# A change to a kernel

A Trainium2 kernel in Tile. Each change is traced through the code before it is run; then its result is given, and at the end why.

## The inputs

From the reference program:

~~~python
D_MODEL = 2048
BATCH = 1
SEQ = 256
DEPTH = 1
DEC_BATCH = 8
DEC_SEQ = 4
PAST_LEN = 2048
PAGE_SIZE = 128
N_MEM = 256
EPS = 1e-6
D_INNER = D_MODEL
SSD_HEAD_DIM = 64
SSD_HEADS = D_INNER // SSD_HEAD_DIM
D_STATE = 128
N_GROUPS = 4
HEADS_PER_GROUP = SSD_HEADS // N_GROUPS
SSD_CONV = 4
CONV_DIM = D_INNER + 2 * N_GROUPS * D_STATE
SSD_CHUNK = 128
GLA_HEADS = 4
GLA_KEY_DIM = D_MODEL // 2
GLA_VAL_DIM = D_MODEL
GLA_HEAD_K = GLA_KEY_DIM // GLA_HEADS
GLA_HEAD_V = GLA_VAL_DIM // GLA_HEADS
GATE_RANK = 16
GATE_TAU = 16.0
GLA_CHUNK = 64
CROSS_HEADS = 4
CROSS_HEAD_DIM = D_MODEL // CROSS_HEADS
FFN_DIM = 5632
FFN_CONV = 3
IN_SIZES = (D_INNER, CONV_DIM, SSD_HEADS, GLA_KEY_DIM, GLA_KEY_DIM, GLA_VAL_DIM, GLA_VAL_DIM, GATE_RANK, D_MODEL, D_MODEL)
IN_DIM = D_INNER + CONV_DIM + SSD_HEADS + 2 * GLA_KEY_DIM + 2 * GLA_VAL_DIM + GATE_RANK + 2 * D_MODEL
kernel_name = "hybrid_ssd_gla_memx_convffn_step"
~~~

The reference program's inputs, by name, type and shape:

~~~text
x_prompt: float32 [1, 256, 2048]
x_sample: float32 [8, 4, 2048]
cache_mem_k: float32 [8, 256, 4, 512]
cache_mem_v: float32 [8, 256, 4, 512]
state_ssd_conv: float32 [8, 3, 3072]
state_ssd: float32 [8, 32, 64, 128]
state_gla: float32 [8, 4, 256, 512]
state_ffn_conv: float32 [8, 2, 11264]
mem_prompt: float32 [1, 256, 2048]
norm_mix: float32 [2048]
w_in: float32 [2048, 15408]
ssd_conv_w: float32 [4, 3072]
ssd_conv_b: float32 [3072]
ssd_dt_bias: float32 [32]
ssd_A_log: float32 [32]
ssd_D: float32 [32]
ssd_norm: float32 [2048]
w_ssd_out: float32 [2048, 2048]
w_gla_gate: float32 [16, 1024]
b_gla_gate: float32 [1024]
gla_norm: float32 [512]
w_gla_out: float32 [2048, 2048]
w_mix_out: float32 [2048, 2048]
norm_cross: float32 [2048]
norm_mem: float32 [2048]
w_cq: float32 [2048, 2048]
w_ck: float32 [2048, 2048]
w_cv: float32 [2048, 2048]
w_co: float32 [2048, 2048]
norm_ffn: float32 [2048]
w_up: float32 [2048, 11264]
ffn_conv_w: float32 [3, 11264]
ffn_conv_b: float32 [11264]
w_down: float32 [5632, 2048]
norm_final: float32 [2048]
~~~

## The kernel

This version passes the check below. Parts that the changes do not touch are left out, as marked.

~~~python
from contextlib import ExitStack
import concourse.bass as bass
import concourse.tile as tile
from concourse import mybir
from concourse._compat import with_exitstack
from concourse.masks import make_identity
F32 = mybir.dt.float32
F32R = mybir.dt.float32r
I32 = mybir.dt.int32
ACT = mybir.ActivationFunctionType
ALU = mybir.AluOpType
AX = mybir.AxisListType
PSUM = bass.MemoryType.PSUM
P = 128
D = 2048
KT = D // P
SEQ = 256
NB = 8
NL = 4
NS = NB * NL
T = SEQ + NS
# ... lines 22 to 28 left out
RB = 3
# ... lines 30 to 34 left out
def hybrid_step(ctx: ExitStack, tc: tile.TileContext, I: dict, O: list):
    nc = tc.nc
    (y_p, y_s, o_pconv, o_pssd, o_pgla, o_pffn, o_pmk, o_pmv, o_sconv, o_sssd, o_sgla, o_sffn) = O
    V, S, G = nc.vector, nc.scalar, nc.gpsimd
    MM, TR = nc.tensor.matmul, nc.tensor.transpose
    def pool(name, bufs=1, **kw):
        return tc.tile_pool(name=name, bufs=bufs, reuse_waits="tile", **kw)
    const = ctx.enter_context(pool("const"))
    wp = ctx.enter_context(pool("wp"))
    big = ctx.enter_context(pool("big"))
    dram = ctx.enter_context(tc.tile_pool(name="dram", bufs=1, space=bass.MemoryType.DRAM))
    ps = ctx.enter_context(tc.tile_pool(name="ps", bufs=1, space=PSUM))
    def acc_tile():
        return ps.tile([P, 512], F32, tag="acc", bufs=4, name="acc")
    def mm_tile():
        return ps.tile([P, 512], F32, tag="mm", bufs=3, name="mm")
# ... lines 51 to 53 left out
    make_identity(nc, ident)
    ones = const.tile([P, P], F32, name="ones")
    V.memset(ones, 1.0)
# ... lines 57 to 63 stand in the diff
        V.tensor_tensor(fold4, fold4, ident[:, q * NS:(q + 1) * NS], ALU.add)
    vcol = const.tile([P, 116], F32, name="vcol")
    scw = const.tile([P, 96], F32, name="scw")
# ... lines 67 to 69 left out
    dcol = const.tile([P, KT], F32, name="dcol")
    dtb = const.tile([32, 1], F32, name="dtb")
    alog = const.tile([32, 1], F32, name="alog")
# ... lines 73 to 87 stand in the diff
        while late:
            late.pop(0)()
    def proj_w(load, ncol, X, nk, cons, N=T):
        nt = (ncol + P - 1) // P
        accs = [acc_tile() for _ in range(nt)]
        for k0 in range(0, nk, 4):
            kn = min(4, nk - k0)
            raw = load(k0, kn)
            for s0 in range(0, kn, 2):
                hi, lo = wsplit(raw[:, s0:s0 + 2, :])
                for j in range(nt):
                    m = min(P, ncol - j * P)
                    a = accs[j][0:m, 0:N]
                    cs = slice(j * P, j * P + m)
# ... lines 102 to 113 left out
    def proj(w, c0, ncol, X, nk, cons, row0=0):
        def load(k0, kn):
            return wload(w[row0 + k0 * P:row0 + (k0 + kn) * P, c0:c0 + ncol].rearrange("(k p) n -> p k n", p=P))
        return proj_w(load, ncol, X, nk, cons)
    def run(*gens):
        for g in gens:
            for _ in g:
                pass
# ... lines 122 to 124 left out
    def weave(main, bg, n_main, n_bg):
        done = 0
        for i, _ in enumerate(main):
            while done < (i + 1) * n_bg // n_main:
                if next(bg, STOP) is STOP:
                    break
                done += 1
        run(bg)
    def split_from(hi, lo, src, scale):
        S.activation(hi, src, ACT.Identity, scale=scale)
        V.scalar_tensor_tensor(lo, src, scale, hi, ALU.mult, ALU.subtract)
    def split(hi, lo, src):
        S.copy(hi, src)
        V.tensor_tensor(lo, src, hi, ALU.subtract)
    def diag(blk, src):
        f = blk.rearrange("p b t -> p (b t)")
        V.tensor_copy(bass.AP(f.tensor, f.offset, [list(f.ap[0]), [NS + NL, NB], [1, NL]]),
                      src.rearrange("p (b l) -> p b l", l=NL))
# ... lines 143 to 146 left out
    def halves(alloc, name):
        ts = [alloc(f"{name}{i}") for i in range(2)]
        def at(k, n=None):
            t, o = ts[k // 8], k % 8
            if n is None:
                return t[:, o, :], t[:, 8 + o, :]
            return t[:, o:o + n, :], t[:, 8 + o:8 + o + n, :]
# ... lines 154 to 159 stand in the diff
        S.activation(r, r, ACT.Exp, scale=-0.5)
        return r
    p1_cm = pool("p1")
    p1 = p1_cm.__enter__()
    causal = p1.tile([P, P], F32, name="causal")
    G.affine_select(causal, ones, pattern=[[1, P]], compare_op=ALU.is_ge, fill=0.0, base=0, channel_multiplier=-1)
# ... lines 166 to 168 left out
    bsel = p1.tile([NS, NB, NL], F32, name="bsel")
    G.affine_select(bsel, ones[0:NS, 0:NS], pattern=[[-4, NB], [0, NL]], compare_op=ALU.is_ge, fill=0.0, base=0,
                    channel_multiplier=1)
    G.affine_select(bsel, bsel, pattern=[[4, NB], [0, NL]], compare_op=ALU.is_ge, fill=0.0, base=3, channel_multiplier=-1)
# ... lines 173 to 201 left out
    mg_d = dram.tile([P, KT, T], F32, name="mg_d")
    x_d = dram.tile([P, KT, T], F32, name="x_d")
    h_d = dram.tile([P, KT, T], F32, name="h_d")
    X = halves(bigr, "xn")
    with pool("p0") as p0:
# ... lines 207 to 212 left out
        G.affine_select(smask, causal[0:NS, 0:NS], pattern=[[-4, NB], [0, NL]], compare_op=ALU.is_ge, fill=0.0, base=0,
# ... lines 214 to 216 left out
        gm_f = p0.tile([P, P], F32, name="gm_f")
        G.affine_select(gm_f, causal, pattern=[[-64, 2], [0, 64]], compare_op=ALU.is_ge, fill=0.0, base=0,
                        channel_multiplier=1)
# ... lines 220 to 230 stand in the diff
            for i in range(2):
                TR(a[:, i * P:(i + 1) * P], mt[:, i, k * P:(k + 1) * P], ident)
            split_from(mn_hi[:, k, :], mn_lo[:, k, :], a[:, 0:SEQ], gmem[:, k:k + 1])
        mss = p0.tile([P, 2, 4], F32, name="mss")
# ... lines 235 to 248 stand in the diff
                        yield wsplit(raw[:, k:k + 1, :])
            accs = [acc_tile() for _ in range(2)]
            ws = feed()
            ready = [next(ws) for _ in range(3)] if prep is not None else []
            for kk in range(KT):
                w_ = next(ws, None)
                if w_ is not None:
                    ready.append(w_)
                hi, lo = ready.pop(0)
                for m in range(2):
                    ms_ = slice(m * P, (m + 1) * P)
                    MM(accs[m], mn_hi[:, kk, ms_], hi[:, 0, :], start=(kk == 0), stop=False)
                    MM(accs[m], mn_lo[:, kk, ms_], hi[:, 0, :], start=False, stop=False)
                for m in range(2):
# ... lines 263 to 268 stand in the diff
            G.dma_start(out=dst[0, :, hd, :].rearrange("(m p) d -> p m d", p=P), in_=t)
        def prep_mem(kk):
            if kk == 0:
                a = mm_tile()
                TR(a[:, 0:KT], mrow, ident[0:KT, 0:KT])
                V.tensor_copy(gmem, a[:, 0:KT])
            mem_prep(kk)
            if kk % 2:
# ... lines 277 to 290 stand in the diff
        xs = p0.tile([P, D], F32, name="xs")
        G.memset(xs, 0.0)
        xts = [xp[:, 0, :], xp[:, 1, :], xs]
        G.dma_start(out=dtb, in_=I["ssd_dt_bias"].unsqueeze(1))
        G.dma_start(out=alog, in_=I["ssd_A_log"].unsqueeze(1))
        r = 0
        for nm, n in names:
            G.dma_start(out=vrow[r:r + n, :], in_=I[nm].rearrange("(t p) -> t p", p=P))
# ... lines 299 to 301 left out
        G.dma_start(out=crow, in_=I["ssd_conv_w"].rearrange("k (t p) -> (k t) p", p=P))
        drow = p0.tile([P, 2 * KT], F32, name="drow")
        G.dma_start(out=drow, in_=I["ssd_D"].unsqueeze(0).to_broadcast([P, 2 * KT]))
        srow = p0.tile([96, 6, P], F32, name="srow")
        for q in range(6):
            G.dma_start(out=srow[:, q, :], in_=I["state_ssd_conv"].rearrange("b k c -> (b k) c")[
                :, q * 512:(q + 1) * 512].rearrange("r (t p) -> t r p", p=P))
        G.dma_start(out=xs[0:NS], in_=I["x_sample"].rearrange("b l d -> (b l) d"))
        for i in range(2):
            G.dma_start(out=xp[:, i, :], in_=I["x_prompt"][0, i * P:(i + 1) * P, :])
        def x_norm():
            sp4 = p0.tile([P, 3, 4], F32, name="sp4")
            ss = p0.tile([P, 3], F32, name="ss")
            for i in (2, 0, 1):
                for q in range(4):
                    junk = p0.tile([P, 512], F32, name="junk")
# ... lines 318 to 325 stand in the diff
            TR(a[:, 128:224], crow, ident[0:96, 0:96])
            yield
            V.tensor_copy(vcol[:, 0:r], a[:, 0:r])
# ... lines 329 to 381 left out
        def dt_load(k0, kn):
            raw = wp.tile([P, kn, 112], F32, tag="raw", bufs=RB, name="raw")
# ... lines 384 to 459 left out
    pa = pa_cm.__enter__()
    def a4(name):
        return pa.tile([P, 4, T], F32, tag="a4", bufs=4, name=name)
    def b2(name):
        return pa.tile([P, 512], F32, tag="b2", bufs=10, name=name)
    def r2(name):
        return pa.tile([P, 512], F32R, tag="r2", bufs=3, name=name)
    def c4(shape, name):
        return pa.tile(shape, F32, tag="c4", bufs=6, name=name)
    def e2(name):
        return pa.tile([P, 2, T], F32, tag="e2", bufs=7, name=name)
    def th_tile():
        return pa.tile([P, T], F32, tag="th", bufs=2, name="th")
    def conv_cache(cache, *ch0):
        a = mm_tile()
        TR(a[0:108, 0:P], cache.rearrange("p w c t -> p (w c t)"), ident)
# ... lines 476 to 485 stand in the diff
        S.activation(out, a, ACT.Identity, scale=scw[:, 72 + ct:73 + ct], bias=vcol[:, cb_o + ct:cb_o + ct + 1])
        S.copy(sp[:, :, 3:7], a[:, SEQ:T].rearrange("p (b l) -> p b l", l=NL))
        S.copy(cache[:, 0:3], a[:, SEQ - 3:SEQ])
        S.copy(cache[:, 3:27].rearrange("p (b k) -> p b k", k=3),
               a[:, SEQ:T].rearrange("p (b l) -> p b l", l=NL)[:, :, 1:NL])
        G.tensor_copy(sp[:, :, 0:3], scst[:, ct, :].rearrange("p (b k) -> p b k", k=3))
        outs = out[:, SEQ:T].rearrange("p (b l) -> p b l", l=NL)
        for k in range(3):
            s = 3 - k
            w = scw[:, 24 * k + ct:24 * k + ct + 1]
            V.scalar_tensor_tensor(out[:, s:SEQ], a[:, 0:SEQ - s], w, out[:, s:SEQ], ALU.mult, ALU.add)
# ... lines 497 to 504 left out
        S.activation(th, a, ACT.Tanh, scale=0.5)
# ... lines 506 to 511 left out
    def stack_r(dst, src):
        S.copy(dst, src)
        for q in (1, 3):
            rows = slice(q * NS, (q + 1) * NS)
# ... lines 516 to 523 left out
        for j2 in range(2):
# ... lines 525 to 528 left out
        late.append(lambda cache=cache: conv_cache(cache, 512 * g))
# ... lines 530 to 540 left out
        for j2 in range(2):
# ... lines 542 to 549 left out
    def ssd_scan(g, xsT, sz):
        bT, cT = bc[0, g], bc[1, g]
        h0 = 8 * g
        abs_, sins = [], []
        def load_decay(q):
            ab = e2("ab")
            G.dma_start(out=ab, in_=acum_d[h0 + 2 * q:h0 + 2 * q + 2, :].partition_broadcast(P))
            abs_.append(ab)
        load_decay(0)
        load_decay(1)
        mab = pa.tile([P, 2, NS], F32, tag="mab", bufs=1, name="mab")
# ... lines 561 to 572 stand in the diff
            MM(a[:, t0:t0 + n], bT[:, t0:t0 + n] if i < 2 else bsr[:, 0, :], cT[:, t0:t0 + n], start=True, stop=True)
        cm = b2("cm").rearrange("p (c n) -> p c n", n=P)
        cbm, btok = cm[:, 0:2, :], cm[:, 2:4, :]
        cbs = pa.tile([P, NS], F32, tag="cbs", bufs=1, name="cbs")
# ... lines 577 to 589 left out
        for i in range(2):
# ... lines 591 to 599 left out
            wx.append(weighted(wtok[:, i, h0:h0 + 8], "wx"))
            if i == 0:
                wx0l = weighted(wtok[:, 3, h0:h0 + 8], "wx0l")
# ... lines 603 to 605 left out
        st0 = b2("st0")
        S.copy(st0, a)
        yield
        a = mm_tile()
        for t in range(4):
            MM(a[:, t * P:(t + 1) * P], wx0l[:, t * P:(t + 1) * P], btok[:, 0, :], start=True, stop=False)
# ... lines 612 to 619 stand in the diff
        for u in range(3):
            if u < 2:
                m = c4([P, 4, SEQ], "m")
                ea = b2("ea").rearrange("p (r n) -> p r n", n=P)
                for w in range(2):
                    ab, rr = abs_[2 * u + w], slice(2 * w, 2 * w + 2)
                    for r in range(2):
                        h = h0 + 4 * u + 2 * w + r
                        for c in range(2):
                            S.activation(m[:, 2 * w + r, c * P:(c + 1) * P], ab[:, r, c * P:(c + 1) * P], ACT.Relu,
                                         scale=-1.0, bias=tokc[:, c, 32 + h:33 + h])
                    S.activation(ea[:, rr], ab[:, :, P:SEQ], ACT.Exp)
# ... lines 632 to 639 left out
            if prev is not None:
                uu, pm, pea = prev
                a = mm_tile()
                for w in range(2):
                    o = w * SEQ
                    for s in range(3):
                        for e in range(2):
                            q = 2 * w + e
                            hs = slice((4 * uu + q) * 64, (4 * uu + q + 1) * 64)
                            rows = slice(64 * e, 64 * e + 64)
                            if s == 0:
                                MM(a[rows, o:o + P], xdt[0][:, hs], pm[:, q, 0:P], start=True, stop=True)
                            elif s == 1:
                                MM(a[rows, o + P:o + SEQ], xdt[1][:, hs], pm[:, q, P:SEQ], start=True, stop=False)
                            else:
                                MM(a[rows, o + P:o + SEQ], st0[:, hs], pea[:, q, :], start=False, stop=True)
                for w in range(2):
                    tt = 2 * uu + w
                    tmp = th_tile()
                    V.scalar_tensor_tensor(tmp[:, 0:SEQ], xsT[:, tt, 0:SEQ], dcol[:, 4 * g + tt:4 * g + tt + 1],
                                           a[:, w * SEQ:(w + 1) * SEQ], ALU.mult, ALU.add)
                    V.tensor_tensor(sz[:, tt, 0:SEQ], tmp[:, 0:SEQ], sz[:, tt, 0:SEQ], ALU.mult)
# ... lines 662 to 669 stand in the diff
            S.activation(mss[:, r, :], mab[:, r, :], ACT.Relu, scale=-1.0, bias=acs[:, 2 * g + r:2 * g + r + 1])
        S.activation(mss, mss, ACT.Exp, scale=-1.0)
        V.tensor_tensor(mss, mss, cbs.unsqueeze(1).to_broadcast([P, 2, NS]), ALU.mult)
# ... lines 673 to 676 left out
        xds = b2("xds")
        V.tensor_tensor(heads(xds), heads(a), hb(dtbd[:, h0:h0 + 8], P), ALU.mult)
        wxs = b2("wxs")
        V.tensor_tensor(heads(wxs), heads(a), hb(wtok[:, 2, h0:h0 + 8], P), ALU.mult)
# ... lines 681 to 695 left out
        for q in range(NB // 2):
            sin = sins[q]
# ... lines 698 to 701 left out
            for e in range(2):
# ... lines 703 to 705 left out
                st = b2("st")
# ... lines 707 to 709 left out
            for t2 in range(2):
# ... lines 711 to 718 left out
                for t in (2 * t2, 2 * t2 + 1):
                    for e in range(2):
                        o = (t - 2 * t2) * 256 + e * P
                        b = 2 * q + e
                        sl_ = sin[:, e, t * P:(t + 1) * P]
# ... lines 724 to 733 stand in the diff
            q, c = slice(NS * r, NS * r + NS), slice(256 * r, 256 * r + 256)
            V.tensor_tensor(ys[q, c], ys[q, c], ysa[0][q, c], ALU.add)
        us = b2("us").rearrange("p (t l) -> p t l", l=P)[:, :, 0:NS]
# ... lines 737 to 741 left out
        V.tensor_tensor(us, us, a[:, 0:4 * NS].rearrange("p (t l) -> p t l", l=NS), ALU.add)
        V.tensor_tensor(sz[:, :, SEQ:T], us, sz[:, :, SEQ:T], ALU.mult)
        yield
        acc = pa.tile([P, T], F32, tag="sq", bufs=1, name="sqa")
        for t in range(4):
            if t == 0:
                S.activation(acc, sz[:, t, :], ACT.Square)
            else:
                s = th_tile()
                S.activation(s, sz[:, t, :], ACT.Square)
                V.tensor_tensor(acc, acc, s, ALU.add)
        yield
# ... lines 754 to 761 stand in the diff
        if n % 2 == 0:
            pairs.append(big.tile([P, KT, T], F32R, tag="bigf", bufs=1, name="un"))
        un = pairs[-1][:, 8 * (n % 2):8 * (n % 2) + 8, :]
# ... lines 765 to 769 left out
        fin.append(un)
    def mo_tile(name):
        return pa.tile([P, 2, T], F32, tag="mo", bufs=4, name=name)
    def out_proj(n, take, j2s=range(KT // 2)):
        w = I["w_ssd_out"] if n < 2 else I["w_gla_out"]
        for j2 in j2s:
            yield from proj(w, 256 * j2, 256, paired(pairs[n]), 8, take(j2), row0=1024 * (n % 2))
    def to_dram(dst, j2, fn):
        m = []
        def cons(j, a):
            if j == 0:
                m.append(mo_tile("mo"))
            fn(m[0][:, j, :], a)
# ... lines 783 to 785 left out
    def gate(o, dst, j2s):
        for j2 in j2s:
            yield from proj(I["w_in"], o + 256 * j2, 256, X, KT,
                            to_dram(dst, j2, lambda m, a: S.activation(m, a, ACT.Tanh, scale=0.5)))
    def first_half(n, dst):
        return out_proj(n, lambda j2: to_dram(dst, j2, lambda m, a: S.copy(m, a)))
    def gated_a():
        got = []
# ... lines 794 to 814 stand in the diff
            def consv(j, a, j2=j2):
                S.copy(vT[:, 2 * j2 + j, :], a)
            yield from proj(I["w_in"], O_V + 512 * h + 256 * j2, 256, X, KT, consv)
        for j2 in range(2):
            def consr(j, a, j2=j2):
                silu2(a, sr[:, j2 * 2 + j, :])
            yield from proj(I["w_in"], O_R + 512 * h + 256 * j2, 256, X, KT, consr)
        eb, qe, ke, kd = e2("eb"), e2("qe"), e2("ke"), e2("kd")
        kde = pa.tile([P, 2, 2, 64], F32, tag="kde", bufs=1, name="kde")
        gw = b2("gw")[:, 0:256]
        for q in (1, 2, 3):
            G.dma_start(out=gw[32 * q:32 * q + 16], in_=I["w_gla_gate"][:, 256 * h:256 * h + 256])
# ... lines 827 to 868 left out
        for _ in proj(I["w_in"], O_K + 256 * h, 256, X, KT, consk):
# ... lines 870 to 873 left out
    def gla_scan(h, eb, qe, ke, kd, kde, vT, sr):
        sq = pa.tile([P, T], F32, tag="sq", bufs=1, name="sqa")
        sins = []
        def load_state(b):
            sin = c4([P, 2, 512], "sin")
            G.dma_start(out=sin, in_=I["state_gla"][b, h].rearrange("(k p) v -> p k v", p=P))
            sins.append(sin)
# ... lines 881 to 900 left out
        for i, (t0, n) in enumerate(TOK):
# ... lines 902 to 927 left out
        vst = r2("vst")
# ... lines 929 to 964 left out
        for b in range(4):
            load_state(b)
        yield
        osa = la_tile()
        MM(osa, atsl, vst, start=True, stop=False)
        for q in range(2):
            for k in (1, 0):
                for j in (3, 2, 1, 0):
                    b = 4 * q + j
                    MM(osa[NS * j:NS * j + NS, :], qdm[:, k, b, :], sins[b][:, k, :], start=False, stop=(q == 1 and k == 0))
            yield
            for b in range(4 * q, 4 * q + 4):
# ... lines 977 to 986 stand in the diff
                if b + 4 < NB:
                    load_state(b + 4)
        os_ = b2("os")
        S.copy(os_, osa)
# ... lines 991 to 996 left out
        yield from finish(sr, sq, rg, False)
# ... lines 998 to 1005 left out
        for _ in range(n):
# ... lines 1007 to 1009 left out
    run(start(0))
    ga = gate(O_GA, ga_d, range(KT // 2))
    gb = gate(O_GB, gb_d, range(KT // 2 - 1))
    for n in range(8):
# ... lines 1014 to 1019 left out
        elif n < 4:
            parts = [nxt, steps(ga, 16 if n == 0 else 24)]
# ... lines 1022 to 1027 stand in the diff
    def bigr2(name):
        return pb.tile([P, KT, T], F32R, tag="bigr2", bufs=2, name=name)
    mx = halves(bigr2, "mx")
# ... lines 1031 to 1033 left out
    def load_b(j2):
        ts = [pc.tile([P, 2, T], F32, tag="mbg", bufs=9, name=x) for x in ("mb", "mg", "gb")]
        for t, d in zip(ts, (mb_d, mg_d, gb_d)):
            if j2 < 7 or d is not gb_d:
                G.dma_start(out=t, in_=d[:, 2 * j2:2 * j2 + 2, :])
        gated.append(ts)
    order = [7] + list(range(7))
    for j2 in order[:3]:
# ... lines 1042 to 1059 left out
        G.dma_start(out=m, in_=x_d[:, 2 * j2:2 * j2 + 2, :])
        hx.append(m)
    for j2 in range(3):
        load_x(j2)
    run(out_proj(3, gated_b, order))
    def sq_add(acc, ht, t):
        if t == 0:
            S.activation(acc, ht, ACT.Square)
        else:
            sq = pb.tile([P, T], F32, tag="sq", bufs=2, name="sq")
            S.activation(sq, ht, ACT.Square)
            V.tensor_tensor(acc, acc, sq, ALU.add)
    def added(ht, t, a, gcol, out, acc):
        V.tensor_tensor(ht, a, ht, ALU.add)
# ... lines 1074 to 1081 stand in the diff
    acc = pb.tile([P, T], F32, tag="sqa", bufs=1, name="sqa")
    for j2 in range(KT // 2):
        def cons(j, a, j2=j2):
            added(hx[j2][:, j, :], 2 * j2 + j, a, vec("norm_cross"), hn, acc)
        run(proj(I["w_mix_out"], 256 * j2, 256, mx, KT, cons))
        G.dma_start(out=h_d[:, 2 * j2:2 * j2 + 2, :], in_=hx[j2])
        if j2 + 3 < KT // 2:
            load_x(j2 + 3)
    rst.append(acc)
# ... lines 1091 to 1096 left out
    def k4(name):
        return px.tile([P, 4, 256], F32, tag="k4", bufs=4, name=name)
# ... lines 1099 to 1105 left out
    qsm = px.tile([P, 4, NS], F32, name="qsm")
# ... lines 1107 to 1128 left out
        S.activation(out, src, ACT.Exp, scale=SC, bias=mx[0:n], accum_out=sm[0:n])
# ... lines 1130 to 1146 left out
    rc = []
    def q_proj(hd):
        qp = []
# ... lines 1150 to 1172 stand in the diff
        vq = big.tile([P, 4, 2, 512], F32, tag="bigf", bufs=1, name="vq")
        def rows():
            while loads and len(got) < 4:
                got.append(mem_rows(*loads.pop(0)))
            return got.pop(0)
        a = mm_tile()
        for e in range(4):
            for i in (3, 2, 1, 0):
                MM(a[32 * i:32 * i + 32, e * P:(e + 1) * P], ident[:, 32 * e:32 * e + 32], qsm.rearrange("p d t -> p (d t)"),
                   start=True, stop=True)
        for i in range(4):
            r = slice(32 * i, 32 * i + 32)
            for q in range(2):
# ... lines 1186 to 1206 stand in the diff
        for d2 in range(2):
            a = transpose_half(kp, d2)
            split(kh[:, 2 * d2:2 * d2 + 2, :], kl[:, 2 * d2:2 * d2 + 2, :], a)
            yield
        for q in range(2):
            for half in range(2):
                scores(q, half)
# ... lines 1214 to 1220 stand in the diff
        prs = []
        for l in range(2):
            a = mm_tile()
            ls = slice(l * P, (l + 1) * P)
            for d in range(4):
                qh, ql = (x[:, d % 2, ls] for x in qps[hd][d // 2])
# ... lines 1227 to 1282 left out
        for d in range(4):
# ... lines 1284 to 1289 left out
            split(*(x[:, 0:SEQ] for x in co(4 * hd + d)), a[:, 0:SEQ])
            yield
        os_ = k4("os").rearrange("p d m -> p (d m)")[:, 0:512]
        S.copy(os_, osa)
# ... lines 1294 to 1297 left out
        split(*(x[:, :, SEQ:T] for x in co(4 * hd, 4)),
              a[:, 0:4 * NS].rearrange("p (d l) -> p d l", l=NS))
        yield
    res = {}
# ... lines 1302 to 1308 stand in the diff
    px_cm.__exit__(None, None, None)
    pf = ctx.enter_context(pool("pf"))
# ... lines 1311 to 1315 left out
    for j2 in range(KT // 2):
        G.dma_start(out=h[:, 2 * j2:2 * j2 + 2, :], in_=h_d[:, 2 * j2:2 * j2 + 2, :])
    acc = pb.tile([P, T], F32, tag="sqa", bufs=1, name="sqa")
# ... lines 1319 to 1321 left out
    for i in range(5):
        src = I["ffn_conv_w"][i] if i < 3 else I["ffn_conv_b"] if i == 3 else I["norm_final"]
        G.dma_start(out=frow[0:88 if i < 4 else KT, i, :], in_=src.rearrange("(t p) -> t p", p=P))
    crows = I["state_ffn_conv"].rearrange("b k c -> (b k) c").rearrange("r (i q t p) -> i t r q p", i=2, t=4, p=P)
    for i in range(2):
        for t in range(4):
            r0 = 64 * i + 16 * t
# ... lines 1329 to 1343 left out
    run(*wo[:5])
    late.append(ffn_cols)
# ... lines 1346 to 1355 stand in the diff
        V.tensor_tensor(u, a[:, 0:SEQ], rf[0][:, 0:SEQ], ALU.mult)
        V.tensor_tensor(sp[:, :, 2:6], a[:, SEQ:T].rearrange("p (b l) -> p b l", l=NL),
                        rf[0][:, SEQ:T].rearrange("p (b l) -> p b l", l=NL), ALU.mult)
        w2, wb = fcol[:, 2, ct:ct + 1], fcol[:, 3, ct:ct + 1]
        S.activation(out[:, 0:SEQ], u, ACT.Identity, scale=w2, bias=wb)
        S.copy(cache[:, 0:2], u[:, SEQ - 2:SEQ])
        S.copy(cache[:, 2:18].rearrange("p (b k) -> p b k", k=2), sp[:, :, 4:6])
        outs = out[:, SEQ:T].rearrange("p (b l) -> p b l", l=NL)
        V.tensor_scalar(outs, sp[:, :, 2:6], w2, wb, ALU.mult, ALU.add)
        for k in range(2):
            s = 2 - k
            V.scalar_tensor_tensor(outs, sp[:, :, k:k + 4], fcol[:, k, ct:ct + 1], outs, ALU.mult, ALU.add)
            V.scalar_tensor_tensor(out[:, s:SEQ], u[:, 0:SEQ - s], fcol[:, k, ct:ct + 1], out[:, s:SEQ], ALU.mult, ALU.add)
    def ffn_caches(todo):
        a = mm_tile()
        for i, (ch0, cache) in enumerate(todo):
            TR(a[0:72, i * P:(i + 1) * P], cache.rearrange("p c t -> p (c t)"), ident)
        n = len(todo)
        st = pf.tile([72, 4, P], F32, tag="fcs", bufs=2, name="fcs")
        S.copy(st[:, 0:n].rearrange("r n p -> r (n p)"), a[0:72, 0:n * P])
        for i, (ch0, cache) in enumerate(todo):
# ... lines 1377 to 1380 left out
    def ffn_up(b0, n):
        pr = bigr2("pr")
        todo = []
        for q0 in range(b0, b0 + n, 4):
            st = fst[:, q0 // 4]
            ca = pf.tile([P, 18, 4], F32, tag="fca", bufs=3, name="fca")
            cg = pf.tile([P, 18, 4], F32, tag="fcg", bufs=3, name="fcg")
            for j2 in range(2):
# ... lines 1389 to 1392 left out
                def consg(j, a, j2=j2, av=av, st=st):
# ... lines 1394 to 1398 left out
                    kk = q0 - b0 + t
                    split(pr[:, kk, :], pr[:, BLK + kk, :], gv)
                c0 = (q0 + 2 * j2) * P
# ... lines 1402 to 1407 left out
    facc = pf.tile([P, T], F32, name="facc")
# ... lines 1409 to 1413 left out
        for j2 in range(KT // 2):
# ... lines 1415 to 1424 left out
    sql = pf.tile([P, T], F32, name="sql")
# ... lines 1426 to 1433 left out
    rows = [(0, slice(0, P)), (P, slice(0, P)), (T - P, slice(P - NS, P))]
    def tail_rows(t):
        for i, (t0, r) in enumerate(rows):
            if t % 4 == 0:
                ybank[i] = mm_tile()
            TR(ybank[i][:, (t % 4) * P:(t % 4 + 1) * P], h[:, t, t0:t0 + P], ident)
            if t % 4 == 3 and t < KT - 1:
                q = t // 4
                (S.copy if i != 1 else V.tensor_copy)(yrow[i][r, q * 512:(q + 1) * 512], ybank[i][r, :])
    pend = None
    for i, (b0, n) in enumerate(blocks):
        pr = ffn_up(b0, n)
        if pend is not None:
            ffn_down(*pend, False)
        pend = (b0, n, pr)
    ffn_down(*pend, True)
# ... lines 1450 to 1460 stand in the diff
        src = yrow[i][r, c0:c1] if c1 <= 1536 else ybank[i][r, 0:512]
        if eng is S:
            S.activation(yrow[i][r, c0:c1], src, ACT.Identity, scale=fr[r, i:i + 1])
        else:
            V.tensor_scalar(yrow[i][r, c0:c1], src, fr[r, i:i + 1], None, ALU.mult)
    def store(i, c0, c1):
        t0, r = rows[i]
        dst = y_p[0, t0:t0 + P, :] if i < 2 else y_s.rearrange("b l d -> (b l) d")
# ... lines 1469 to 1476 stand in the diff
    scaled(V, 2, 0, 1536)
    scaled(S, 2, 1536, 2048)
    store(2, 0, 2048)
_INS = ['x_prompt', 'x_sample', 'cache_mem_k', 'cache_mem_v', 'state_ssd_conv', 'state_ssd', 'state_gla',
        'state_ffn_conv', 'mem_prompt', 'norm_mix', 'w_in', 'ssd_conv_w', 'ssd_conv_b', 'ssd_dt_bias', 'ssd_A_log',
# ... lines 1482 to 1486 left out
def kernel(**inputs):
# ... lines 1488 to 1493 left out
    arrays, ins = {}, {}
    for name in _INS:
        a = _np.ascontiguousarray(inputs[name])
        arrays[f"in_{name}_dram"] = a
        ins[name] = nc.dram_tensor(f"in_{name}_dram", a.shape, _mybir.dt.from_np(a.dtype), kind="ExternalInput").ap()
# ... lines 1499 to 1504 left out
~~~

## The check

Each version is built for the chip and then run in the instruction-level simulator with its race detector on. The run must end, and the outputs must be finite and agree with the reference within bounds. A version can fail by a data race, a semaphore race, a deadlock, NaN or inf, wrong values, a read of memory that it has not written, or a refusal by the build. The simulator fills memory that was never written with NaN and refuses most reads of bytes that still belong to an earlier tile. Tile gives a tile its slot at its first write; tiles of one tag take their slots in the order in which the code first writes them, while other ready work may be reordered; a deadlock over slots is found when the kernel is built. The race detector takes semaphore waits and drains, with what follows from them, as order. Queue order serves between TensorE's matmuls and transposes, except in the row-tile case below; on another engine it does not order a compute instruction's write after an earlier compute instruction's read, whatever the distance. It also counts as data races, when nothing orders them, two engines on one PSUM bank and 32-partition quadrant, reads included; two matmuls from different row tiles of one tiling mode into one bank and quadrant; and two Pool instructions in which different Q7 cores both read or both write the same 16 partitions, the cores being counted from each operand's start partition. A wait on an engine's compute instruction covers its earlier compute instructions. Most reads of SBUF or PSUM bytes last written under another tensor's name are refused, padding included.

## Change 1, to the kernel above

~~~diff
--- before.py
+++ after.py
@@ -57,7 +57,7 @@
     epsc = const.tile([P, 3], F32, name="epsc")
     V.memset(epsc[:, 0:1], EPS)
     V.memset(epsc[:, 1:2], 4.0 * EPS)
-    S.copy(epsc[:, 2:3], epsc[:, 0:1])
+    S.activation(epsc[:, 2:3], epsc[:, 0:1], ACT.Sqrt)
     fold4 = const.tile([P, NS], F32, name="fold4")
     V.tensor_tensor(fold4, ident[:, 0:NS], ident[:, NS:2 * NS], ALU.add)
     for q in (2, 3):
@@ -73,15 +73,30 @@
     def vec(name):
         o, n = vofs[name]
         return vcol[:, o:o + n]
+    last_lo = [None]
     def wsplit(raw):
         hi = wp.tile(list(raw.shape), F32R, tag="whi", bufs=WB, name="whi")
         S.copy(hi, raw)
         lo = wp.tile(list(raw.shape), F32R, tag="wlo", bufs=WB, name="wlo")
-        V.tensor_tensor(lo, raw, hi, ALU.subtract)
+        last_lo[0] = V.tensor_tensor(lo, raw, hi, ALU.subtract)
         return hi, lo
+    due = []
+    loads_done = [0]
+    def later(n, fn):
+        due.append((loads_done[0] + n, fn))
+        due.sort(key=lambda x: x[0])
+    def behind(raw_dma):
+        loads_done[0] += 1
+        with tc.issue_after(raw_dma.ins):
+            for _ in range(2):
+                if due and due[0][0] <= loads_done[0]:
+                    due.pop(0)[1]()
+    def drain():
+        while due:
+            due.pop(0)[1]()
     def wload(src):
         raw = wp.tile([P, src.shape[1], src.shape[2]], F32, tag="raw", bufs=RB, name="raw")
-        nc.sync.dma_start(out=raw, in_=src)
+        behind(nc.sync.dma_start(out=raw, in_=src))
         return raw
     late = []
     def flush():
@@ -154,6 +169,13 @@
         return at
     def paired(u):
         return lambda k: (u[:, k % 4 + k // 4 * 8, :], u[:, 4 + k % 4 + k // 4 * 8, :])
+    def summed(tile, sq):
+        hl = [tile(x) for x in ("sqh", "sql")]
+        split(*hl, sq)
+        a = mm_tile()
+        for i in range(2):
+            MM(a[:, 0:T], ones.bitcast(F32R), hl[i], start=(i == 0), stop=(i == 1))
+        return a
     def rstd_from(pl, ssq, n, four=False):
         r = pl.tile([P, T], F32, tag="rstd", bufs=1, name="rstd")
         S.activation(r, ssq, ACT.Ln, scale=1.0 / n, bias=epsc[:, 1:2] if four else epsc[:, 0:1])
@@ -220,11 +242,11 @@
         V.tensor_copy(gmask, gm_f)
         vrow = p0.tile([P, P], F32, name="vrow")
         mrow = p0.tile([KT, P], F32, name="mrow")
+        mt = p0.tile([P, 2, D], F32, tag="rows", name="mt")
+        def mem_load(eng, c0, c1):
+            eng.dma_start(out=mt[:, :, c0:c1], in_=I["mem_prompt"][0, :, c0:c1].rearrange("(i p) c -> p i c", p=P))
+        mem_load(S, 0, 256)
         S.dma_start(out=mrow, in_=I["norm_mem"].rearrange("(t p) -> t p", p=P))
-        mt = p0.tile([P, 2, D], F32, tag="rows", name="mt")
-        def mem_load(q):
-            for cs in ([slice(0, 256), slice(256, 512)] if q == 0 else [slice(q * 512, (q + 1) * 512)]):
-                nc.sync.dma_start(out=mt[:, :, cs], in_=I["mem_prompt"][0, :, cs].rearrange("(i p) c -> p i c", p=P))
         gmem = p0.tile([P, KT], F32, name="gmem")
         def mem_prep(k):
             a = acc_tile() if k % 2 else mm_tile()
@@ -235,14 +257,19 @@
         mrs = p0.tile([P, 2], F32, name="mrs")
         def mem_proj(w, hd, dst, prep=None):
             def feed():
-                if prep is not None:
-                    mem_load(0)
                 for k0 in range(0, KT, 2):
-                    raw = wload(w[k0 * P:(k0 + 2) * P, 512 * hd:512 * hd + 512].rearrange("(k p) n -> p k n", p=P))
+                    src = w[k0 * P:(k0 + 2) * P, 512 * hd:512 * hd + 512].rearrange("(k p) n -> p k n", p=P)
+                    if prep is not None and k0 == 0:
+                        raw = wp.tile([P, 2, 512], F32, tag="raw", bufs=RB, name="raw")
+                        nc.sync.dma_start(out=raw[:, 0:1, :], in_=src[:, 0:1, :])
+                        nc.sync.dma_start(out=raw[:, 1:2, :], in_=src[:, 1:2, :])
+                        mem_load(nc.sync, 256, 512)
+                    else:
+                        raw = wload(src)
                     if prep is not None and k0 in (2, 4):
-                        mem_load(k0 // 2)
+                        mem_load(nc.sync, 256 * k0, 256 * k0 + 512)
                         if k0 == 4:
-                            mem_load(3)
+                            mem_load(nc.sync, 1536, 2048)
                     for k in range(2):
                         if prep is not None:
                             prep(k0 + k)
@@ -263,6 +290,10 @@
                     ms_ = slice(m * P, (m + 1) * P)
                     MM(accs[m], mn_hi[:, kk, ms_], lo[:, 0, :], start=False, stop=(kk == KT - 1))
                 yield
+            if prep is not None:
+                V.tensor_reduce(mrs, mss, AX.X, ALU.add)
+                S.activation(mrs, mrs, ACT.Sqrt, scale=1.0 / D, bias=epsc[:, 0:1])
+                V.reciprocal(mrs, mrs)
             t = p0.tile([P, 2, 512], F32, tag="mp", bufs=2, name="mp")
             for m in range(2):
                 S.activation(t[:, m, :], accs[m], ACT.Identity, scale=mrs[:, m:m + 1])
@@ -277,14 +308,10 @@
                 sq = p0.tile([P, 512], F32, name="junk")
                 i, q = kk // 2 % 2, kk // 4
                 S.activation(sq, mt[:, i, q * 512:(q + 1) * 512], ACT.Square, accum_out=mss[:, i, q:q + 1])
-            if kk == KT - 1:
-                V.tensor_reduce(mrs, mss, AX.X, ALU.add)
-                S.activation(mrs, mrs, ACT.Ln, scale=1.0 / D, bias=epsc[:, 0:1])
-                S.activation(mrs, mrs, ACT.Exp, scale=-0.5)
         with tc.manual_schedule(engines={mybir.EngineType.PE, mybir.EngineType.Activation, mybir.EngineType.DVE,
                                         mybir.EngineType.SP}):
             wm = mm_tile()
-            for _ in range(9):
+            for _ in range(8):
                 MM(wm[:, 0:P], ones, ones, start=True, stop=True)
             run(mem_proj(I["w_ck"], 0, o_pmk, prep_mem))
         xp = p0.tile([P, 2, D], F32, tag="rows", name="xp")
@@ -318,8 +345,8 @@
                     S.activation(junk, xts[i][:, q * 512:(q + 1) * 512], ACT.Square, accum_out=sp4[:, i, q:q + 1])
                     yield
             V.tensor_reduce(ss, sp4, AX.X, ALU.add)
-            S.activation(ss, ss, ACT.Ln, scale=1.0 / D, bias=epsc[:, 0:1])
-            S.activation(ss, ss, ACT.Exp, scale=-0.5)
+            S.activation(ss, ss, ACT.Sqrt, scale=1.0 / D, bias=epsc[:, 0:1])
+            V.reciprocal(ss, ss)
             yield
             a = mm_tile()
             TR(a[:, 0:r], vrow[0:r, :], ident[0:r, 0:r])
@@ -476,10 +503,12 @@
         st = pa.tile([P, P], F32, tag="cst", bufs=2, name="cst")
         S.copy(st[0:108], a[0:108, 0:P])
         n = cache.shape[3]
-        for w, c0 in enumerate(ch0):
-            r = 27 * n * w
-            for o, r0, r1 in ((o_pconv[0], r, r + 3 * n), (o_sconv.rearrange("b k c -> (b k) c"), r + 3 * n, r + 27 * n)):
-                nc.sync.dma_start(out=o[:, c0:c0 + n * P].rearrange("k (t p) -> k t p", p=P), in_=st[r0:r1])
+        def put():
+            for w, c0 in enumerate(ch0):
+                r = 27 * n * w
+                for o, r0, r1 in ((o_pconv[0], r, r + 3 * n), (o_sconv.rearrange("b k c -> (b k) c"), r + 3 * n, r + 27 * n)):
+                    nc.sync.dma_start(out=o[:, c0:c0 + n * P].rearrange("k (t p) -> k t p", p=P), in_=st[r0:r1])
+        later(4, put)
     def conv_silu(ct, a, out, cache):
         cb_o = vofs["ssd_conv_b"][0]
         sp = pa.tile([P, NB, 8], F32, tag="sp", bufs=3, name="sp")
@@ -561,12 +590,12 @@
         for r in range(4):
             G.dma_start(out=mab[r * NS:(r + 1) * NS],
                         in_=acum_d[h0:h0 + 8, SEQ:T].rearrange("(a r) t -> r a t", r=4)[r].partition_broadcast(NS))
-        def load_state(q):
-            sin = c4([P, 2, 512], "sin")
+        for q in range(NB // 2):
+            sins.append(c4([P, 2, 512], "sin"))
             for e in range(2):
-                G.dma_start(out=sin[:, e, :].rearrange("p (t n) -> p t n", n=P),
-                            in_=I["state_ssd"][2 * q + e, h0:h0 + 8].rearrange("(t e) x n -> (e x) t n", e=2))
-            sins.append(sin)
+                later(1 + 2 * q + e, lambda q=q, e=e: nc.sync.dma_start(
+                    out=sins[q][:, e, :].rearrange("p (t n) -> p t n", n=P),
+                    in_=I["state_ssd"][2 * q + e, h0:h0 + 8].rearrange("(t e) x n -> (e x) t n", e=2)))
         bsr = rep4(bT[:, SEQ:T].unsqueeze(1), "bsr")
         a = mm_tile()
         for i, (t0, n) in enumerate(TOK):
@@ -612,8 +641,8 @@
             MM(a[:, t * P:(t + 1) * P], wx[1][:, t * P:(t + 1) * P], btok[:, 1, :], start=False, stop=True)
         sf = b2("sf")
         S.copy(sf, a)
-        nc.sync.dma_start(out=o_pssd[0, h0:h0 + 8].rearrange("(t e) x n -> (e x) t n", e=2),
-                          in_=sf.rearrange("p (t n) -> p t n", n=P))
+        later(3, lambda: nc.sync.dma_start(out=o_pssd[0, h0:h0 + 8].rearrange("(t e) x n -> (e x) t n", e=2),
+                                                 in_=sf.rearrange("p (t n) -> p t n", n=P)))
         yield
         mss = pa.tile([P, 2, NS], F32, tag="mss", bufs=1, name="mss")
         prev = None
@@ -662,8 +691,6 @@
             if u < 2:
                 prev = (u, m, ea)
             yield
-        load_state(0)
-        load_state(1)
         xsr = rep4(xsT[:, :, SEQ:T], "xsr")
         diag(cdm, cT[:, SEQ:T])
         for r in range(2):
@@ -724,10 +751,9 @@
                         V.scalar_tensor_tensor(sl_, sl_, elcol[:, 4 * g + t, b:b + 1], a[:, o:o + P], ALU.mult, ALU.add)
                 yield
             for e in range(2):
-                nc.sync.dma_start(out=o_sssd[2 * q + e, h0:h0 + 8].rearrange("(t e) x n -> (e x) t n", e=2),
-                                  in_=sin[:, e, :].rearrange("p (t n) -> p t n", n=P))
-            if q + 2 < NB // 2:
-                load_state(q + 2)
+                later(2, lambda q=q, e=e: nc.sync.dma_start(
+                    out=o_sssd[2 * q + e, h0:h0 + 8].rearrange("(t e) x n -> (e x) t n", e=2),
+                    in_=sins[q][:, e, :].rearrange("p (t n) -> p t n", n=P)))
         ys = b2("ys")
         V.tensor_tensor(heads(ys), heads(ysi[0]), hb(eas[:, h0:h0 + 8], P), ALU.mult)
         for r in range(2):
@@ -754,8 +780,7 @@
         yield from finish(sz, acc, vec("ssd_norm")[:, 4 * g:4 * g + 4], True)
     fin, pairs = [], []
     def finish(u, sq, gcol, four):
-        ssq = mm_tile()
-        MM(ssq[:, 0:T], ones, sq, start=True, stop=True)
+        ssq = summed(lambda x: pa.tile([P, 512], F32R, tag="b2", bufs=10, name=x)[:, 0:T], sq)
         rstd = rstd_from(pa, ssq[:, 0:T], 512, four)
         yield
         n = len(fin)
@@ -794,21 +819,21 @@
         def load(j2):
             ts = [mo_tile("ma"), mo_tile("ga")]
             for t, d in zip(ts, (ma_d, ga_d)):
-                G.dma_start(out=t, in_=d[:, 2 * j2:2 * j2 + 2, :])
+                nc.sync.dma_start(out=t, in_=d[:, 2 * j2:2 * j2 + 2, :])
             got.append(ts)
-        load(0)
-        load(1)
+        for j2 in range(2):
+            later(1 + j2, lambda j2=j2: load(j2))
         def take(j2):
             def cons(j, a):
                 m, g = got[j2]
                 V.tensor_tensor(m[:, j, :], a, m[:, j, :], ALU.add)
                 V.scalar_tensor_tensor(m[:, j, :], g[:, j, :], 1.0, m[:, j, :], ALU.add, ALU.mult)
                 if j == 1:
-                    nc.sync.dma_start(out=mg_d[:, 2 * j2:2 * j2 + 2, :], in_=m)
+                    later(2, lambda: nc.sync.dma_start(out=mg_d[:, 2 * j2:2 * j2 + 2, :], in_=m))
                     if j2 + 2 < KT // 2:
-                        load(j2 + 2)
+                        later(3, lambda: load(j2 + 2))
             return cons
-        yield from out_proj(1, take)
+        return out_proj(1, take)
     def gla_proj(h, out):
         vT, sr = a4("vT"), a4("sr")
         for j2 in range(2):
@@ -977,10 +1002,11 @@
                 sin = sins[b]
                 kb = pa.tile([P, 256], F32R, tag="kb", bufs=2, name="kb")
                 V.tensor_scalar(kb, kst, bmask[:, b:b + 1], None, ALU.mult)
+                up = [mm_tile() for _ in range(2)]
                 for k in range(2):
-                    a = mm_tile()
-                    MM(a, kb[:, k * P:(k + 1) * P], vst, start=True, stop=True)
-                    V.scalar_tensor_tensor(sin[:, k, :], sin[:, k, :], eb[:, k, SEQ + 4 * b + 3:SEQ + 4 * b + 4], a,
+                    MM(up[k], kb[:, k * P:(k + 1) * P], vst, start=True, stop=True)
+                for k in range(2):
+                    V.scalar_tensor_tensor(sin[:, k, :], sin[:, k, :], eb[:, k, SEQ + 4 * b + 3:SEQ + 4 * b + 4], up[k],
                                            ALU.mult, ALU.add)
                     yield
                 nc.sync.dma_start(out=o_sgla[b, h].rearrange("(k p) v -> p k v", p=P), in_=sin)
@@ -1022,6 +1048,7 @@
         else:
             parts = [nxt, steps(gb, 8)] if n == 5 else [steps(gb, 48)]
         weave(chain(*parts), scan, N_MAIN[n], N_BG[n])
+    drain()
     pa_cm.__exit__(None, None, None)
     p1_cm.__exit__(None, None, None)
     pb = ctx.enter_context(pool("pb"))
@@ -1074,8 +1101,7 @@
         split_from(*out(t), ht, gcol[:, t:t + 1])
         sq_add(acc, ht, t)
     def rstd_of():
-        ssq = mm_tile()
-        MM(ssq[:, 0:T], ones, rst.pop(), start=True, stop=True)
+        ssq = summed(lambda x: pb.tile([P, T], F32R, tag="sq", bufs=2, name=x), rst.pop())
         return rstd_from(pb, ssq[:, 0:T], D)
     rst = []
     hn = halves(bigr, "hn")
@@ -1150,23 +1176,27 @@
         qps.append(qp)
         for j2 in range(2):
             def cons(j, a, j2=j2):
-                if not rc:
-                    rc.append(rstd_of())
                 if j == 0:
                     qp.append((q2("qh"), q2("ql")))
                 d = 2 * j2 + j
                 qs = px.tile([P, T], F32, tag="qs", bufs=2, name="qs")
                 V.tensor_tensor(qs, a, rc[0], ALU.mult)
                 split(qp[j2][0][:, j, :], qp[j2][1][:, j, :], qs[:, 0:SEQ])
-                G.tensor_copy(qsm[:, d, :], qs[:, SEQ:T])
+                S.copy(qsm[:, d, :], qs[:, SEQ:T])
             yield from proj(I["w_cq"], 512 * hd + 256 * j2, 256, hn, KT, cons)
-    def mem_rows(src, name):
+    def mem_rows(src, name, eng=G):
         t = x4(name)
-        G.dma_start(out=t, in_=src.rearrange("(p m) d -> p m d" if name == "kc" else "(m p) d -> p m d", p=P))
+        eng.dma_start(out=t, in_=src.rearrange("(p m) d -> p m d" if name == "kc" else "(m p) d -> p m d", p=P))
         return t
+    def turn(kc, b):
+        t = k4("kT").rearrange("p d m -> p (d m)")
+        V.transpose(t, kc.rearrange("p s d -> p (s d)"))
+        return t.rearrange("p (s x c) -> p x s c", s=2, c=32)
     def attend(hd):
         loads = [(I["cache_mem_k"][b, :, hd, :], "kc") for b in range(NB)]
         loads.insert(4, (o_pmk[0, :, hd, :], "kp"))
+        if hd == 0:
+            loads = loads[4:]
         loads.append((o_pmv[0, :, hd, :], "vp"))
         loads += [(I["cache_mem_v"][b, :, hd, :], "vc") for b in range(4, NB)]
         got = []
@@ -1186,21 +1216,18 @@
                 S.copy(xq[r, :, :, 32 * q + 4 * i:32 * q + 4 * i + 4],
                        a[r].rearrange("p (x q j l) -> p q x j l", q=2, j=4, l=NL)[:, q])
         ssc = la_tile()
-        kT = []
-        def turn(b):
-            kc = rows()
-            t = k4("kT").rearrange("p d m -> p (d m)")
-            V.transpose(t, kc.rearrange("p s d -> p (s d)"))
-            kT.append(t.rearrange("p (s x c) -> p x s c", s=2, c=32))
-            if b < 4:
-                G.dma_start(out=vq[:, b], in_=I["cache_mem_v"][b, :, hd, :].rearrange("(m p) d -> p m d", p=P))
+        kT = list(turned) if hd == 0 else []
+        def load_v(b):
+            G.dma_start(out=vq[:, b], in_=I["cache_mem_v"][b, :, hd, :].rearrange("(m p) d -> p m d", p=P))
         def scores(q, half):
             for x in range(8 * half, 8 * half + 8):
                 for j in (3, 2, 1, 0):
                     MM(ssc[NS * j:NS * j + NS, 0:64], xq[:, x, j, 16 * q:16 * q + 32], kT[4 * q + j][:, 4 * (x % 4) + x // 4],
                        start=(q == 0 and x == 0), stop=(q == 1 and x == 15))
         for b in range(4):
-            turn(b)
+            if hd:
+                kT.append(turn(rows(), b))
+            load_v(b)
             yield
         kp = rows()
         kh, kl = r4("kTh"), r4("kTl")
@@ -1214,7 +1241,7 @@
                 yield
             if q == 0:
                 for b in range(4, NB):
-                    turn(b)
+                    kT.append(turn(rows(), b))
                     yield
         mxl = px.tile([P, 1], F32, tag="mx", bufs=3, name="mxl")
         V.tensor_reduce(mxl, ssc[:, 0:64], axis=AX.X, op=ALU.max)
@@ -1302,7 +1329,19 @@
     def out_cons(j2):
         return lambda j, a: added(res["h"][:, 2 * j2 + j, :], 2 * j2 + j, a, vec("norm_ffn"), res["hf"], res["acc"])
     wo = [proj(I["w_co"], 256 * j2, 256, co, KT, out_cons(j2)) for j2 in range(KT // 2)]
-    run(q_proj(0))
+    late.append(lambda: rc.append(rstd_of()))
+    first = []
+    for b in range(4):
+        later(1 + b, lambda b=b: first.append(mem_rows(I["cache_mem_k"][b, :, 0, :], "kc", nc.sync)))
+    turned = []
+    def ahead():
+        for i in range(12):
+            yield
+        for b in range(4):
+            with tc.issue_after(last_lo[0].ins):
+                turned.append(turn(first[b], b))
+            yield
+    weave(q_proj(0), ahead(), 16, 16)
     for hd in range(4):
         main = q_proj(hd + 1) if hd < 3 else chain(steps(wo[0], 6), steps(wo[1], 6))
         weave(main, attend(hd), 16 if hd < 3 else 12, 28)
@@ -1346,10 +1385,9 @@
     run(*wo[5:])
     rst.append(acc)
     rf = []
+    late.append(lambda: rf.append(rstd_of()))
     store = []
     def ffn_conv(ct, a, out, st, cache):
-        if not rf:
-            rf.append(rstd_of())
         u = pf.tile([P, SEQ], F32, tag="fu", bufs=3, name="fu")
         sp = pf.tile([P, NB, 6], F32, tag="fsp", bufs=4, name="fsp")
         G.tensor_copy(sp[:, :, 0:2], st.rearrange("p (b k) -> p b k", k=2))
@@ -1450,11 +1488,15 @@
     late.pop(0)()
     a = acc_tile()
     fr = pf.tile([P, 3], F32, name="fr")
+    b = acc_tile()
     for i, (t0, _) in enumerate(rows):
-        MM(a[:, i:i + 1], facc[:, t0:t0 + P], ones[:, 0:1], start=True, stop=False)
-        MM(a[:, i:i + 1], sql[:, t0:t0 + P], ones[:, 0:1], start=False, stop=True)
+        MM(b[:, i:i + 1], facc[:, t0:t0 + P], ones[:, 0:1], start=True, stop=True)
+    V.tensor_copy(fr, b[:, 0:3])
+    for i, (t0, _) in enumerate(rows):
+        MM(a[:, i:i + 1], sql[:, t0:t0 + P], ones[:, 0:1], start=True, stop=True)
     flush()
-    S.activation(fr, a[:, 0:3], ACT.Sqrt, scale=1.0 / D, bias=epsc[:, 0:1])
+    V.tensor_tensor(fr, a[:, 0:3], fr, ALU.add)
+    S.activation(fr, fr, ACT.Sqrt, scale=1.0 / D, bias=epsc[:, 0:1])
     V.reciprocal(fr, fr)
     def scaled(eng, i, c0, c1):
         r = rows[i][1]
@@ -1469,8 +1511,10 @@
         nc.sync.dma_start(out=dst[:, c0:c1], in_=yrow[i][r, c0:c1])
     for i in range(2):
         scaled(V, i, 0, 512)
+        if i == 0:
+            store(i, 0, 512)
         scaled(S, i, 512, 1024)
-        store(i, 0, 1024)
+        store(i, 512 if i == 0 else 0, 1024)
         scaled(V, i, 1024, 1536)
         scaled(S if i == 0 else V, i, 1536, 2048)
         store(i, 1024, 2048)
~~~

### Trace

1. The diff in order.
 - `epsc[:, 2:3]` becomes a Sqrt.
 - `wsplit` records `last_lo`. `later`, `behind` and `drain` form a queue of deferred DMAs, popped at most two per `wload`.
 - `summed` gives a hi/lo F32R split and two matmuls into one `mm` bank. `finish` and `rstd_of` use it, with tags `b2` and `sq`.
 - The `mt` loads are re-cut. `mrs` moves after the projection loop and uses Sqrt and reciprocal. Warm-up goes from 9 to 8 matmuls, and `ss` changes like `mrs`.
 - Deferred: `conv_cache` stores, SSD state loads and stores, `o_pssd`, and the `gated_a` loads and stores. `gated_a` now returns a generator.
 - The GLA update takes two `mm` banks at once. `drain()` stands before `pa` closes.
 - Cross: `rc` goes through `late`, `qsm` moves to ScalarE, and four `kc` tiles are loaded and turned early.
 - FFN: `rf` goes through `late`. The tail has two PSUM banks summed through `fr`, and one store is cut in two.

2. `epsc[:, 2:3]`: who reads column 2? The printed biases use columns 0 and 1 only. The source column 0 is written by VectorE before it, and Tile makes that dependency. No printed line changes value.

3. `mt` pieces. The ACT DMA writes 0:256. k0=0 loads 256:512, k0=2 loads 512:1024, and k0=4 loads 1024:1536 and 1536:2048. `prep(0)` and `prep(1)` read columns 0..255. The Square at kk=1 reads 0:512, both halves already traced. kk=5 reads 512:1024, loaded at k0=2. kk=15 reads 1536:2048, loaded at k0=4. `raw` at k0=0 is filled by two DMAs covering [:,0:1] and [:,1:2], before `wsplit`. Nothing is read unwritten.

4. `mrs` is computed after the loop, once `prep` has run for kk=0..15, so all eight `mss` columns exist (i = kk//2%2, q = kk//4 over odd kk). sqrt then reciprocal equals exp(-0.5 ln). Later heads with `prep=None` reuse `mrs`. Values agree.

5. `summed`: hi goes to F32R by ScalarE, lo = src − hi by VectorE, and the two matmuls into `a[:, 0:T]` carry start on i=0 and stop on i=1. T=288, so 288·4 = 1152 bytes fit one 2 KiB bank, as the Trainium skill's PSUM page requires. The group is one bank, one start. Slots: `sq` has bufs=2 and exactly two tiles sqh, sql of 1152 bytes; earlier `sq` users have been read. `b2` tiles are [P,512] and only 0:288 is written and read.

6. Is `ones.bitcast(F32R)` legal, since `ones` was memset as F32? 1.0 is exact under any rounding, so the value is right, and the bytes keep the tensor's name. Whether the builder wants an F32R operand to have an F32R producer the Trainium skill does not say. This stays an open risk of a refusal.

7. Deferred SSD loads: items due at +1..+8 loads, and `behind` pops up to two per load. A 256-column projection with KT=16 makes 4 `wload` calls, so three such projections cover all eight even with some backlog. `sins[q]` is read only in the last part of the scan, after the u loop. N_MAIN and N_BG are left out, so the exact distance is unseen. The lambdas bind `q` and `e` by default arguments.

8. Slots of `c4` (6): four sins plus two `m` per scan. In the next scan sin0 and sin1 can take the two old `m` slots. sin2 needs old sin0, whose two stores were due two loads after its update. Could an SP load stand before the store that frees its slot? `due` is sorted by load count and the sort is stable, so the older store with a due count no greater goes first; old sin0 is far older. Closed by `due.sort(key=lambda x: x[0])`.

9. `conv_cache`: `put` captures its own `st`; `cst` has two slots and `put` is due four loads later. One `conv_cache` per group is printed, with several projections between groups. The third `st` write follows the first `put`.

10. `gated_a`: load j2=0 is due at +1 and j2=1 at +2, counted from the call. `out_proj(1)` has nk=8, so two loads per j2. If it starts at once, `got[0]` and `got[1]` exist after load 2. The consumer of j2 runs after load 2j2+2; its store is due at 2j2+4, the next load at 2j2+5, the reader at 2j2+6. The `mo` slots are 4 = two pairs, and the store precedes the load that reuses its slot. The call site is left out. If other `mo` users or the `ma_d` writes came between call and run, the order would be worse; no printed line shows that.

11. GLA `up`: two of three `mm` banks held across one yield. The third serves the woven main, and each `up[k]` is freed by its own VectorE read. A single group per bank, start and stop both set.

12. `rc`: `late.append(lambda: rc.append(rstd_of()))` precedes `q_proj(0)`; the `rst` push precedes that. `rc[0]` is read in `cons`, so a `flush()` must come earlier in `proj_w`. That line is left out; the same holds for `rf[0]`. A missed flush would be a Python index error.

13. `ahead`: 12 yields pass, then one `turn` per step. The projection runs 16 steps over 8 loads, so by step 13 at least 6 loads are done and `first[0..3]` exist (due +1..+4, `due` empty after `drain`). The `k4` tag has 4 slots, filled by `turned`. `loads[4:]` starts with `kp`, matching `kp = rows()` for hd=0. The turns of b=4..7 follow `scores(0, ...)`, which frees the slots.

14. Tail: `b` holds three columns, each its own start and stop matmul. The start clears bits, not data, so earlier columns survive. `V.tensor_tensor(fr, a[:, 0:3], fr, ...)` has one PSUM input, which the PSUM page permits. Stores for i=0 cover 0:512, 512:1024 and 1024:2048; i=1 covers 0:1024 and 1024:2048. Complete.

15. Weighing: no printed line yields a fault. Open points are the F32R bitcast at build, the hidden flush position, and the call site of `gated_a`. The riskiest new access is the reuse of `mo` and `c4` slots by deferred SP loads, closed by the sorted `due` list with stores due before the loads that reuse them. The forecast is a pass.

Verdict before the run: it passes the check (chance of passing: 66 in 100).

### Result

The version passed the check.

## Why change 1 passed

A near version read memory that it had not written, or went out of bounds:

~~~text
RuntimeError: Attempt to read data for sbuf tensor ga_9713 (id: 1595) accessed memory that's potentially conflicting with
  - mo_9431 (line 800, id: 1551)
~~~

From that version to this one (the hunks that bear on the fault; 5 others are left out):

~~~diff
--- before.py
+++ after.py
@@ -81,21 +81,18 @@
         last_lo[0] = V.tensor_tensor(lo, raw, hi, ALU.subtract)
         return hi, lo
-    asked, ready_out = [], []
+    due = []
+    loads_done = [0]
+    def later(n, fn):
+        due.append((loads_done[0] + n, fn))
+        due.sort(key=lambda x: x[0])
     def behind(raw_dma):
-        for w in ready_out:
-            w[0] -= 1
-        if asked or (ready_out and ready_out[0][0] <= 0):
-            with tc.issue_after(raw_dma.ins):
-                if asked:
-                    asked.pop(0)()
-                if ready_out and ready_out[0][0] <= 0:
-                    ready_out.pop(0)[1]()
-    def store_later(n, fn):
-        ready_out.append([n, fn])
+        loads_done[0] += 1
+        with tc.issue_after(raw_dma.ins):
+            for _ in range(2):
+                if due and due[0][0] <= loads_done[0]:
+                    due.pop(0)[1]()
     def drain():
-        while asked:
-            asked.pop(0)()
-        while ready_out:
-            ready_out.pop(0)[1]()
+        while due:
+            due.pop(0)[1]()
     def wload(src):
         raw = wp.tile([P, src.shape[1], src.shape[2]], F32, tag="raw", bufs=RB, name="raw")
@@ -823,9 +820,8 @@
             ts = [mo_tile("ma"), mo_tile("ga")]
             for t, d in zip(ts, (ma_d, ga_d)):
-                asked.append(lambda t=t, d=d: nc.sync.dma_start(out=t, in_=d[:, 2 * j2:2 * j2 + 2, :]))
+                nc.sync.dma_start(out=t, in_=d[:, 2 * j2:2 * j2 + 2, :])
             got.append(ts)
-        load(0)
-        load(1)
-        yield
+        for j2 in range(2):
+            later(1 + j2, lambda j2=j2: load(j2))
         def take(j2):
             def cons(j, a):
@@ -834,9 +830,9 @@
                 V.scalar_tensor_tensor(m[:, j, :], g[:, j, :], 1.0, m[:, j, :], ALU.add, ALU.mult)
                 if j == 1:
-                    asked.insert(0, lambda: nc.sync.dma_start(out=mg_d[:, 2 * j2:2 * j2 + 2, :], in_=m))
+                    later(2, lambda: nc.sync.dma_start(out=mg_d[:, 2 * j2:2 * j2 + 2, :], in_=m))
                     if j2 + 2 < KT // 2:
-                        load(j2 + 2)
+                        later(3, lambda: load(j2 + 2))
             return cons
-        yield from out_proj(1, take)
+        return out_proj(1, take)
     def gla_proj(h, out):
         vT, sr = a4("vT"), a4("sr")
~~~

The easiest place to break was `gated_a`. Its `cons` reads `got[j2]`, tiles of the four-slot tag `mo`, and the loads that fill them are deferred.

In the near version `load` called `mo_tile` and `got.append(ts)` at once but put each DMA in `asked`, which gave up one entry per `wload`. With nk=8 a j2 makes two loads, yet it asked for three entries: the `mg_d` store, put in front, then `ma` and `ga`. Even with no backlog, loads 1 and 2 issue `ma` and `ga` of j2=0. Load 3 then takes the store and load 4 takes `ma` of j2=1, so `cons` of j2=1 reads a `ga` that nothing has written. The message fits: `ga_9713` read bytes still conflicting with `mo_9431`. Which j2 it was is not printed, so the pair is likely.

Now `later(3, lambda: load(j2 + 2))` makes tile, both DMAs and `got.append(ts)` one entry, and `for _ in range(2)` pops two. A j2 adds two entries against four pops. The load falls due at 2*j2+5 and its reader comes after 2*j2+6. A late load would leave `got[j2]` missing, an index error in building, not a stale read. The deciding rule, that the simulator refuses most reads of bytes that still belong to an earlier tile, is the check's.

On a chip. No chip run of this version is shown, and a pass in the simulator leaves that open.

The trace in hindsight. One printed step is miscounted: step 11 holds two `mm` banks across a yield, but the VectorE read of `up[0]` stands before the first `yield`, so only `up[1]` is still unread across it; the verdict does not turn on this. Step 10 decided it: its counts 2j2+4, 2j2+5 and 2j2+6 recount correctly and put the load before its reader. It did not count queue capacity, two entries against four pops per j2, nor note that tile and DMA now share one entry. Step 15 named slot reuse and the sorted list as the main risk; the near run shows a read before the first write.

The pass settles, for this build, the F32R bitcast of step 6, the hidden flush of step 12 and the unseen call site of step 10. Steps 7 and 8 rested on left-out lines or an assumed slot order, step 9 on an assumed number of projections, and step 13 on an unseen yield position.

To carry over. When tile loads are deferred to a queue drained a fixed number per load, count entries added against entries popped per reader step, and check that the tile becomes visible to its reader only where its DMA is issued, or that its reader comes after the deferred DMA.
